# Start-up of the first layer: the last quarter of x transposed by VectorE and DMA instead of TensorE, with load order, unit order and one Strassen set adjusted

A Trainium2 kernel in Tile, reviewed for correctness before it was run.

## The reference

~~~python
import math
import jax, jax.numpy as jnp
from jax import lax
import numpy as np
D_MODEL = 2048
BATCH = 1
SEQ = 256
DEPTH = 2
POOL_WINDOWS = (2, 4, 8, 16)
N_POOL_GROUPS = len(POOL_WINDOWS)
POOL_GROUP_DIM = D_MODEL // N_POOL_GROUPS
HEAD_DIM = 128
N_HEADS = D_MODEL // HEAD_DIM
DILATED_BRANCHES = ((128, 1), (512, 4), (2048, 16))
ATTN_BLOCK = 128
D_FF = 128 * ((8 * D_MODEL // 3 + 127) // 128)
CONV_WIDTH = 3
N_A_LAYERS = DEPTH // 2
N_B_LAYERS = DEPTH - N_A_LAYERS
DEEPNORM_ALPHA = (2.0 * DEPTH) ** 0.25
DEEPNORM_BETA = (8.0 * DEPTH) ** -0.25
LN_EPS = 1e-5
NEG_INF = -1e30
kernel_name = "yoco_pool_dilated_attn_convffn_deepnorm"
def layer_norm(x, g, b):
    xf = x.astype(jnp.float32)
    mu = jnp.mean(xf, axis=-1, keepdims=True)
    var = jnp.mean(jnp.square(xf - mu), axis=-1, keepdims=True)
    y = (xf - mu) * lax.rsqrt(var + LN_EPS) * g.astype(jnp.float32) + b.astype(jnp.float32)
    return y.astype(x.dtype)
def pool_mixer(h, w_in, w_grp, scale, w_out):
    B_, S, D = h.shape
    p = (h @ w_in).reshape(B_, S, N_POOL_GROUPS, POOL_GROUP_DIM).astype(jnp.float32)
    cs = jnp.cumsum(p, axis=1)
    t = jnp.arange(S)
    outs = []
    for g, w in enumerate(POOL_WINDOWS):
        c = cs[:, :, g]
        lag = jnp.pad(c[:, :S - w], ((0, 0), (w, 0), (0, 0)))
        cnt = jnp.minimum(t + 1, w).astype(jnp.float32)[None, :, None]
        outs.append((c - lag) / cnt - p[:, :, g])
    pooled = jnp.stack(outs, axis=2).astype(h.dtype)
    mixed = jnp.einsum('bsgc,gcd->bsgd', pooled, w_grp).reshape(B_, S, D) * scale
    return mixed @ w_out
def _dilated_branch(q, k, v, window, dilation):
    B_, S, H, Dh = q.shape
    L = S // dilation
    wr = window // dilation
    assert wr <= ATTN_BLOCK
    N = B_ * dilation
    def to_res(a):
        return a.reshape(B_, L, dilation, H, Dh).transpose(0, 2, 3, 1, 4).reshape(N, H, L, Dh)
    nb = -(-L // ATTN_BLOCK)
    Lp = nb * ATTN_BLOCK
    qr = jnp.pad(to_res(q), ((0, 0), (0, 0), (0, Lp - L), (0, 0)))
    kr = jnp.pad(to_res(k), ((0, 0), (0, 0), (ATTN_BLOCK, Lp - L), (0, 0)))
    vr = jnp.pad(to_res(v), ((0, 0), (0, 0), (ATTN_BLOCK, Lp - L), (0, 0)))
    qb = qr.reshape(N, H, nb, ATTN_BLOCK, Dh)
    kb = kr.reshape(N, H, nb + 1, ATTN_BLOCK, Dh)
    vb = vr.reshape(N, H, nb + 1, ATTN_BLOCK, Dh)
    kw = jnp.concatenate([kb[:, :, :-1], kb[:, :, 1:]], axis=3)
    vw = jnp.concatenate([vb[:, :, :-1], vb[:, :, 1:]], axis=3)
    s = jnp.einsum('nhbqd,nhbkd->nhbqk', qb, kw).astype(jnp.float32) * (1.0 / math.sqrt(Dh))
    qi = jnp.arange(ATTN_BLOCK)[:, None]
    kj = jnp.arange(2 * ATTN_BLOCK)[None, :]
    dist = ATTN_BLOCK + qi - kj
    band = (dist >= 0) & (dist <= wr)
    key_pos = jnp.arange(nb)[:, None, None] * ATTN_BLOCK - ATTN_BLOCK + kj[None]
    mask = band[None] & (key_pos >= 0)
    s = jnp.where(mask, s, NEG_INF)
    m = jnp.max(s, axis=-1, keepdims=True)
    pr = jnp.exp(s - m)
    den = jnp.sum(pr, axis=-1)
    o = jnp.einsum('nhbqk,nhbkd->nhbqd', pr, vw.astype(jnp.float32)) / den[..., None]
    lse = m[..., 0] + jnp.log(den)
    o = o.reshape(N, H, Lp, Dh)[:, :, :L].reshape(B_, dilation, H, L, Dh)
    o = o.transpose(0, 3, 1, 2, 4).reshape(B_, S, H, Dh)
    lse = lse.reshape(N, H, Lp)[:, :, :L].reshape(B_, dilation, H, L)
    lse = lse.transpose(0, 3, 1, 2).reshape(B_, S, H)
    return o, lse
def dilated_attention(h, k, v, w_q, w_o):
    B_, S, _ = h.shape
    q = (h @ w_q).reshape(B_, S, N_HEADS, HEAD_DIM)
    outs, lses = [], []
    for window, dil in DILATED_BRANCHES:
        o, lse = _dilated_branch(q, k, v, window, dil)
        outs.append(o)
        lses.append(lse)
    wts = jax.nn.softmax(jnp.stack(lses, axis=0), axis=0)
    o = jnp.sum(wts[..., None] * jnp.stack(outs, axis=0), axis=0)
    return o.reshape(B_, S, D_MODEL).astype(h.dtype) @ w_o
def conv_ffn(h, w_up, conv_w, conv_b, w_down):
    S = h.shape[1]
    u = h @ w_up
    up = jnp.pad(u, ((0, 0), (CONV_WIDTH - 1, 0), (0, 0)))
    c = conv_b + up[:, 0:S] * conv_w[0]
    for j in range(1, CONV_WIDTH):
        c = c + up[:, j:j + S] * conv_w[j]
    gate, val = jnp.split(c, 2, axis=-1)
    return (jax.nn.silu(gate) * val) @ w_down
def setup_inputs(seed: int = 0) -> dict:
    key = jax.random.key(seed)
    ks = jax.random.split(key, 20)
    f32 = jnp.float32
    D, G, C, F = D_MODEL, N_POOL_GROUPS, POOL_GROUP_DIM, D_FF
    def nrm(k, shape, scale):
        return jax.random.normal(k, shape, f32) * scale
    return {
        "x": nrm(ks[0], (BATCH, SEQ, D), 1.0),
        "pool_w_in": nrm(ks[1], (N_A_LAYERS, D, D), D ** -0.5),
        "pool_w_grp": nrm(ks[2], (N_A_LAYERS, G, C, C), C ** -0.5),
        "pool_scale": 1.0 + nrm(ks[3], (N_A_LAYERS, D), 0.1),
        "pool_w_out": nrm(ks[4], (N_A_LAYERS, D, D), D ** -0.5 * DEEPNORM_BETA),
        "attn_w_q": nrm(ks[5], (N_B_LAYERS, D, D), D ** -0.5),
        "attn_w_o": nrm(ks[6], (N_B_LAYERS, D, D), D ** -0.5 * DEEPNORM_BETA),
        "shared_w_k": nrm(ks[7], (D, D), D ** -0.5),
        "shared_w_v": nrm(ks[8], (D, D), D ** -0.5 * DEEPNORM_BETA),
        "ffn_w_up": nrm(ks[9], (DEPTH, D, 2 * F), D ** -0.5 * DEEPNORM_BETA),
        "ffn_conv_w": nrm(ks[10], (DEPTH, CONV_WIDTH, 2 * F), CONV_WIDTH ** -0.5),
        "ffn_conv_b": nrm(ks[11], (DEPTH, 2 * F), 0.02),
        "ffn_w_down": nrm(ks[12], (DEPTH, F, D), F ** -0.5 * DEEPNORM_BETA),
        "ln1_g": 1.0 + nrm(ks[13], (DEPTH, D), 0.02),
        "ln1_b": nrm(ks[14], (DEPTH, D), 0.02),
        "ln2_g": 1.0 + nrm(ks[15], (DEPTH, D), 0.02),
        "ln2_b": nrm(ks[16], (DEPTH, D), 0.02),
    }
def reference(x, pool_w_in, pool_w_grp, pool_scale, pool_w_out, attn_w_q, attn_w_o,
              shared_w_k, shared_w_v, ffn_w_up, ffn_conv_w, ffn_conv_b, ffn_w_down,
              ln1_g, ln1_b, ln2_g, ln2_b):
    B_, S, _ = x.shape
    h = x
    k_shared = None
    v_shared = None
    for i in range(DEPTH):
        if i < N_A_LAYERS:
            mix = pool_mixer(h, pool_w_in[i], pool_w_grp[i], pool_scale[i], pool_w_out[i])
        else:
            if i == N_A_LAYERS:
                k_shared = (h @ shared_w_k).reshape(B_, S, N_HEADS, HEAD_DIM)
                v_shared = (h @ shared_w_v).reshape(B_, S, N_HEADS, HEAD_DIM)
            j = i - N_A_LAYERS
            mix = dilated_attention(h, k_shared, v_shared, attn_w_q[j], attn_w_o[j])
        h = layer_norm(DEEPNORM_ALPHA * h + mix, ln1_g[i], ln1_b[i])
        ff = conv_ffn(h, ffn_w_up[i], ffn_conv_w[i], ffn_conv_b[i], ffn_w_down[i])
        h = layer_norm(DEEPNORM_ALPHA * h + ff, ln2_g[i], ln2_b[i])
    return h
_drawn_inputs = setup_inputs
def setup_inputs(seed=0):
    import zlib
    import numpy as np
    out = dict(_drawn_inputs(seed))
    spreads = {}
    factors = {'ffn_conv_b': 8.0}
    for name, (base, spread) in spreads.items():
        noise = np.random.default_rng([zlib.crc32(name.encode()), seed]).standard_normal(out[name].shape)
        drawn = base * np.exp(spread * noise) if base else spread * noise
        out[name] = __import__('jax').numpy.asarray(drawn.astype(out[name].dtype))
    for name, factor in factors.items():
        out[name] = (out[name] * factor).astype(out[name].dtype)
    return out
~~~

## The kernel before

This version passed the check below.

Parts that the change does not touch are left out, as marked.

~~~python
import math
from contextlib import ExitStack
import concourse.bass as bass
import concourse.tile as tile
from concourse import mybir
from concourse._compat import with_exitstack
from concourse.masks import make_identity
F32 = mybir.dt.float32
F32R = mybir.dt.float32r
I32 = mybir.dt.int32
AF = mybir.ActivationFunctionType
OP = mybir.AluOpType
AX = mybir.AxisListType
D = 2048
T = 256
P = 128
NQ = 4
FF = 5504
NF = FF // P
ALPHA = 4.0 ** 0.25
EPS = 1e-5
SP_AHEAD = 3
WARM = 5
WARM2 = 2
LD_AHEAD = 5
NEG = -1e30
@with_exitstack
def trunk(ctx: ExitStack, tc: tile.TileContext, x, pool_w_in, pool_w_grp, pool_scale, pool_w_out,
# ... lines 29 to 31 left out
    V, A, PE = nc.vector, nc.scalar, nc.tensor
    ctx.enter_context(tc.manual_schedule())
    const = ctx.enter_context(tc.tile_pool(name="const", bufs=1))
    rawp = ctx.enter_context(tc.tile_pool(name="rawp", bufs=3))
    wp = ctx.enter_context(tc.tile_pool(name="wp", bufs=SP_AHEAD + 1))
    xcp = ctx.enter_context(tc.tile_pool(name="xcp", bufs=7))
    hp = ctx.enter_context(tc.tile_pool(name="hp", bufs=5))
    lnp = ctx.enter_context(tc.tile_pool(name="lnp", bufs=1))
    psp = ctx.enter_context(tc.tile_pool(name="psp", bufs=4, space=bass.MemoryType.PSUM))
    def pair(nm):
        return psp.tile([P, 2, 512], F32, name=nm, tag="ps")
# ... lines 43 to 56 left out
    raw, wh, wl = {}, {}, {}
    pending, before = [], {}
    def pieces(i, nk):
        return [slice(k, k + 1) for k in range(nk)] if i < 4 else [slice(0, nk)]
    def do_load(i, part=None):
# ... lines 62 to 65 left out
        if not part:
            raw[i] = rawp.tile([P, nk, n], F32, name=f"raw{i}", tag="raw")
        rows = src.rearrange("(k p) n -> p k n", p=P)
        ks = pieces(i, nk)
        for s in ks if part is None else ks[1:] if part else ks[:1]:
            nc.sync.dma_start(raw[i][:, s], rows[:, s])
    def do_split(i):
        if len(units[i]) > 3:
# ... lines 74 to 76 left out
        wh[i] = wp.tile(shape, F32R, name=f"wh{i}", tag="wh")
        wl[i] = wp.tile(shape, F32R, name=f"wl{i}", tag="wl")
        for j, s in enumerate(pieces(i, r.shape[1])):
            A.copy(wh[i][:, s], r[:, s])
            V.tensor_tensor(wl[i][:, s], r[:, s], wh[i][:, s].bitcast(F32), OP.subtract)
            if i == 0 and j == 0:
                x_quad(0, (1,))
    B1, B2, N1, N2 = slice(0, 4, 2), slice(1, 4, 2), slice(256, 512), slice(0, 256)
    def split_sums(i, kind):
        h = wh[i] = wp.tile([P, 4, 512], F32R, name=f"wh{i}", tag="wh")
        l = wl[i] = wp.tile([P, 4, 512], F32R, name=f"wl{i}", tag="wl")
# ... lines 88 to 102 left out
    def ahead(i):
        while state["loaded"] < min(len(units), i + LD_AHEAD + 1):
            do_load(state["loaded"])
            state["loaded"] += 1
        n = max(0, min(i - 1, SP_AHEAD) if i > 2 else 0)
# ... lines 108 to 110 left out
    def later(n, fn):
        if n == 0:
            fn()
        else:
            pending.append([n, fn])
    def run_units(upto):
        while state["done"] < upto:
            i = state["done"]
            ahead(i)
            for fn in before.pop(i, ()):
                fn()
            mm, post = units[i][1:3]
# ... lines 123 to 133 left out
    XW = T + 2
    def mm_quad(xq, ps, first, last, mode, mid):
# ... lines 136 to 157 left out
        return go
    def group(w, r0s, c0, ncol, xqs, post, mode="ab", mids=()):
        ps = []
        for j, (r0, nr) in enumerate(r0s):
            last = j == len(r0s) - 1
            units.append((w[r0:r0 + nr, c0:c0 + ncol],
                          mm_quad(xqs[j], ps, j == 0, last, mode, mids[j] if j < len(mids) else None),
                          (lambda: post(ps)) if last else None))
    def group_tm(w, r0s, c0, ncol, xqs, post, apart=False, seven=(), early=None):
# ... lines 167 to 169 left out
        def opened():
            t = pair("t")
            ps.append(t[:, 0, :])
            if not apart:
                ps.append(t[:, 1, :])
            if seven:
                t = pair("s")
                ps.extend([t[:, 0, :], t[:, 1, :]])
        opening, closing = (min(seven), max(seven)) if seven else (None, None)
        def mk_seven(kind, j):
            fst, fin, op, cl = j == 0, j == len(r0s) - 1, j == opening, j == closing
            def go(h, l):
# ... lines 182 to 194 left out
                for left, k0, n, b, half, opens, ends in prods:
                    to = ps[b][:, 256 * half:256 * half + 256]
                    for kk in range(2):
                        xh, xl, k = left(0, kk), left(1, kk), k0 + 2 * kk
                        PE.matmul(to, xh, h[:, k, n], start=opens and kk == 0, stop=False)
                        PE.matmul(to, xh, l[:, k, n], start=False, stop=False)
                        PE.matmul(to, xl, h[:, k, n], start=False, stop=ends and kk == 1)
            return go
        def go_t(h, l, q, t, j, to=None, c=slice(0, 512)):
            nk = h.shape[1]
            s = slice(t * P, t * P + P)
            to = ps[t] if to is None else to
            for k in range(nk):
                xh, xl = q[:, k, 0, s], q[:, k, 1, s]
                PE.matmul(to, xh, h[:, k, c], start=j == 0 and k == 0, stop=False)
                PE.matmul(to, xh, l[:, k, c], start=False, stop=False)
                PE.matmul(to, xl, h[:, k, c], start=False, stop=j == len(r0s) - 1 and k == nk - 1)
        def mk(j):
            def go(h, l):
                if j == 0:
                    opened()
                held.append((h, l, xqs[j]()))
                if not apart:
                    for t in range(2):
# ... lines 219 to 221 left out
                if j == len(r0s) - 1:
                    post(0, ps[0])
                    for half in range(2):
                        c = slice(256 * half, 256 * half + 256)
                        ps.append(bank("th"))
                        for i in range(j + 1):
                            go_t(*held[i], 1, i, ps[1 + half][:, :256], c)
                        post(1, ps[1 + half], half)
            return go
        def done():
            if not apart:
# ... lines 233 to 237 left out
                for y, z in ST.pop("onto", ()):
                    nc.gpsimd.dma_start(y, z, accum_op=OP.add)
        for j, (r0, nr) in enumerate(r0s):
            src = w[r0:r0 + nr, c0:c0 + ncol]
            if j in seven:
                end = None if j < closing else leave if j < len(r0s) - 1 else lambda: (leave(), done())
                units.append((src, mk_seven("a", j), None, "a"))
                units.append((None, mk_seven("b", j), end, "b"))
                continue
            units.append((src, mk(j), done if j == len(r0s) - 1 else None))
    def w4(nm):
        return lnp.tile([P, 4, T], F32, name=nm, tag="w4")
    def quad_tile(nm):
        return xcp.tile([P, 4, 2, XW], F32R, name=nm, tag="xc")
    def lo_part(dst, src, n):
        V.tensor_tensor(dst[:, 0:n, 1, :T], src, dst[:, 0:n, 0, :T].bitcast(F32), OP.subtract)
    def split_act(dst, src):
        n = src.shape[1]
        A.copy(dst[:, 0:n, 0, :T], src)
# ... lines 257 to 259 left out
    H, XC, XP, ST = {}, {}, {}, {}
    vec, cvec, gbx = [], [], {}
    ident = const.tile([P, P], F32, name="ident")
    onesd = const.tile([P, P], F32, name="onesd")
    ones4 = const.tile([P, P], F32R, name="ones4")
    epst = const.tile([P, 1], F32, name="epst")
    inv = const.tile([P, 1, 16], F32, name="inv")
    cnt = const.tile([P, 3, P], F32, name="cnt")
    negm = const.tile([P, 3, P], F32, name="negm")
    xsrcs = [lambda j=j: XC[j] for j in range(4)]
    psrcs = [lambda j=j: XP[j] for j in range(4)]
    def resid_last(c, first, lay, which, after):
# ... lines 272 to 295 left out
    def square(q, m):
        if m == 0:
            ST["sq"] = lnp.tile([P, 4, T], F32, name="sq", tag="sq")
        A.activation(ST["sq"][:, m:m + 2], H[q][:, m:m + 2], AF.Square)
    def fold(src, acc, nm, dt=F32):
        t2, t1 = ST["w4"][:, 0:2, :], ST["w4"][:, 2, :]
        V.tensor_tensor(t2, src[:, 0:2, :], src[:, 2:4, :], OP.add)
        if acc is None:
            t1 = lnp.tile([P, T], dt, name=nm, tag=nm[0])
# ... lines 305 to 316 left out
    def shift(s, first, lay, which):
# ... lines 318 to 321 left out
        else:
            cs = pools["ffn"].tile([P, 2, T], F32, name="cs", tag="xs", bufs=1)[:, 0:1, :]
# ... lines 324 to 340 left out
        def less(q):
            nc.gpsimd.dma_start(H[q], cb, accum_op=OP.add)
        later(1, one)
        later(2, two)
# ... lines 345 to 347 left out
    def xp(q, lay, which):
        g0 = 32 * which
        XP[q] = t = quad_tile("xp")
        for m in range(4):
            g = vec[lay][:, g0 + 4 * q + m:g0 + 4 * q + m + 1]
# ... lines 353 to 356 left out
    def chain(ps, lay, which, after):
        PE.matmul(ps[:, :T], onesd, ST["S"], start=True, stop=True)
        PE.matmul(ps[:, T:], onesd, ST["Q"], start=True, stop=True)
        rm = lnp.tile([P, 4, T], F32, name="rm", tag="sq")
# ... lines 361 to 372 left out
        def affine(q):
            XC[q] = quad_tile("xc")
            for m in range(4):
                j = 4 * q + m
                A.activation(H[q][:, m, :], H[q][:, m, :], AF.Identity,
                             scale=vec[lay][:, g0 + j:g0 + j + 1], bias=vec[lay][:, g0 + 16 + j:g0 + 17 + j])
            A.copy(XC[q][:, :, 0, :T], H[q])
        def lo(q):
            lo_part(XC[q], H[q], 4)
            if after is not None:
                later((8, 11, 14, 17)[q], lambda: after(q))
# ... lines 384 to 391 left out
    def norm_evac(ps, nb, dst):
        wgb = lnp.tile([P, 4, 2], F32, name="wgb", tag="wgb", bufs=2)
        for m, n, p in pairs(ps, nb):
            A.copy(wgb[:, m:m + n, :], p[:, :n, T:XW])
        for m0, n, p in pairs(ps, nb):
            V.tensor_tensor(dst(slice(m0, m0 + n)), p[:, :n, :T], ST["rs"].to_broadcast([P, n, T]), OP.mult)
            for m in range(m0, m0 + n):
                t = dst(m)
                V.scalar_tensor_tensor(t, ST["mr"], wgb[:, m, 0:1], t, op0=OP.mult, op1=OP.subtract)
                A.activation(t, t, AF.Identity, scale=-1.0, bias=wgb[:, m, 1:2])
    def turns(mark, n, nb):
        a, b = units[mark:mark + n], units[mark + n:mark + n + nb]
        units[mark:mark + n + nb] = a[:n - 1] + b[:1] + a[n - 1:] + b[1:]
# ... lines 405 to 408 left out
    PADW = 16
    pooled_q, mixed_q = {}, {}
    def pool_post(g):
        def post(ps):
# ... lines 413 to 418 left out
                if g < 3:
                    V.tensor_tensor(y, y, b[:, :, T:], OP.add)
            cur, lo, sh = p, 0, 1
            while sh < w:
                nxt = pp.tile([P, 4, PADW + T], F32, name="sw", tag="sw", bufs=2)
                V.tensor_tensor(nxt[:, :, lo + sh:], cur[:, :, lo + sh:], cur[:, :, lo:PADW + T - sh], OP.add)
                cur, lo, sh = nxt, lo + sh, 2 * sh
            po = pp.tile([P, 4, PADW + T], F32, name="po", tag="sw", bufs=2)[:, :, :T]
            n = w - 1
            e = pp.tile([P, 4, 16], F32, name="edge", tag="edge", bufs=2)
            V.tensor_tensor(e[:, :, :n], cur[:, :, PADW:PADW + n], inv[:, :, :n].to_broadcast([P, 4, n]), OP.mult)
            V.tensor_tensor(po[:, :, :n], e[:, :, :n], p[:, :, PADW:PADW + n], OP.subtract)
            V.scalar_tensor_tensor(po[:, :, n:], cur[:, :, PADW + n:], 1.0 / w, p[:, :, PADW + n:],
                                   op0=OP.mult, op1=OP.subtract)
            def two():
                pooled_q[g] = quad_tile("pooled")
                split_act(pooled_q[g], po)
            later(1, two)
        return post
    def grp_post(g):
        def post(ps):
            mixed_q[g] = t = quad_tile("mixed")
            for m in range(4):
                sc = vec[0][:, 64 + 4 * g + m:65 + 4 * g + m]
                A.activation(t[:, m, 0, :T], ps[m][:, :T], AF.Copy, scale=sc)
                V.scalar_tensor_tensor(t[:, m, 1, :T], ps[m][:, :T], sc, t[:, m, 0, :T].bitcast(F32),
                                       op0=OP.mult, op1=OP.subtract)
        return post
    XIN = {}
    def x_quad(q, halves=(0, 1)):
        xin = XIN
        if halves[0] == 0:
            H[q] = hp.tile([P, 4, T], F32, name="h", tag="h")
            XC[q] = quad_tile("xc")
        for half in halves:
            ps = bank("xT")
            for kk in range(2):
                for t in range(2):
                    k = 2 * half + kk
                    PE.transpose(ps[:, kk * T + t * P:kk * T + t * P + P], xin[q, t][:, k * P:(k + 1) * P], ident)
            pv2 = ps.rearrange("p (k t) -> p k t", k=2)
            s = slice(2 * half, 2 * half + 2)
            A.copy(XC[q][:, s, 0, :T], pv2)
            V.tensor_tensor(XC[q][:, s, 1, :T], pv2, XC[q][:, s, 0, :T].bitcast(F32), OP.subtract)
            before.setdefault(q, []).append(lambda s=s, pv2=pv2: A.copy(H[q][:, s, :], pv2))
    def add_in(g, mids=()):
        group(pool_w_in[0], rows4, 512 * g, 512, xsrcs, pool_post(g), mode="a" if g == 3 else "ab", mids=mids)
    def add_grp(g):
        group(pool_w_grp[0, g], [(0, 512)], 0, 512, [lambda: pooled_q[g]], grp_post(g), mode="a")
    marks = []
    add_in(3, mids=[lambda q=q: x_quad(q) for q in (1, 2, 3)])
    add_in(2)
    add_grp(3)
    add_in(1)
    add_grp(2)
    add_in(0)
    add_grp(1)
    mark = len(units)
    add_last(pool_w_out[0], [(512 * j, 512) for j in (3, 2, 1, 0)], [lambda j=j: mixed_q[j] for j in (3, 2, 1, 0)],
             True, 0, 0, after=lambda q: to_tokens(q))
    outs = units[mark:]
    del units[mark:]
    units.extend(outs[:2])
    add_grp(0)
    units.extend([outs[2], outs[4], outs[3]] + outs[5:])
    marks.append(len(units))
    def ffn(lay):
        w_up, w_dn = ffn_w_up[lay], ffn_w_down[lay]
        gq, gates, xs = {}, {}, {}
        chunks = [(0, 3), (3, 6), (6, 8), (8, 11)]
        every = (0, 1, 2, 3)
        sevens = {q: every for q in range(8)}
        sets = {0: "C", 1: "A", 2: "B", 3: "C", 4: "A", 5: "B", 6: "A", 7: "CB"[lay], 9: "A"}
        if lay == 1:
            sevens[9] = (0, 2)
        else:
            sevens[7] = (0, 1, 2)
        free, done = {}, {}
        def pads():
            u = pools["ffn"].tile([P, 4, 2 + T], F32, name="u", tag="t4")
            V.memset(u[:, :, 0:2], 0.0)
            return u
        def evac(ps, nb, mode):
            u = pads()
            if mode == "x":
                norm_evac(ps, nb, lambda m: u[:, m, 2:])
                return u
            for m, n, p in pairs(ps, nb):
                y = u[:, m:m + n, 2:]
                A.copy(y, p[:, :n, T:])
                V.tensor_tensor(y, y, p[:, :n, :T], OP.add)
            return u
        def conv(u, blk0, nb, then, quick=False):
            cv = cvec[lay]
            c = pools["ffn"].tile([P, 4, T], F32, name="c", tag="t4")
            for m in range(nb):
                j = blk0 + m
                A.activation(c[:, m, :], u[:, m, 2:], AF.Identity, scale=cv[:, 2, j:j + 1], bias=cv[:, 3, j:j + 1])
            def tap(i, to):
                for m in range(nb):
                    j = blk0 + m
                    A.activation(to[:, m, :], u[:, m, i:i + T], AF.Copy, scale=cv[:, i, j:j + 1])
                V.tensor_tensor(c[:, :nb], c[:, :nb], to[:, :nb], OP.add)
            def second():
                tap(1, pools["ffn"].tile([P, 4, T], F32, name="a", tag="t4"))
            def third():
                tap(0, u[:, :, 0:T])
                then(c)
            for n, fn in ((1, second), (2, third)):
                later(0 if quick else n, fn)
        def gate_post(q, nb, mode):
            def post(ps):
                later(2 if mode == "x" else 0, lambda: gate_chain(q, nb, mode, ps))
            return post
        def gate_chain(q, nb, mode, ps):
                u = evac(ps, nb, mode)
                def gated(c):
                    def three():
                        A.activation(c[:, :nb], c[:, :nb], AF.Silu)
                        gates[q] = c
                    later(1, three)
                later(1, lambda: conv(u, 4 * q, nb, gated))
        def left_sums(q, s):
            where = sets[q]
            fp = pools["ffn"]
            pool, tag = {"A": (lnp, "sq"), "B": (hp, "h"), "C": (fp, "xsc")}[where]
            two = pool.tile([P, 2, 2, 2, P], F32R, name="xs01", tag=tag, bufs=1 if where == "C" else None)
            def apart():
                return [lnp.tile([P, 2, P], F32R, name=f"xs3{nm}", tag=nm) for nm in ("S", "Q")]
            if where == "B":
                one = apart()
            else:
                one = fp.tile([P, 2, 2, P], F32R, name="xs2", tag="xs" if where == "A" else "xsd", bufs=1)
                one = [one[:, 0], one[:, 1]]
            if len(sevens[q]) < 4:
                own = apart()
            else:
# ... lines 556 to 558 left out
            f = pools["ffn"].tile([P, 4, 2 + T], F32, name="f", tag="t4")[:, :, :T]
# ... lines 560 to 577 left out
        def val_chain(q, nb, mode, ps):
            u = evac(ps, nb, mode)
            def valued(c):
                s = gates.pop(q)
                V.tensor_tensor(s[:, :nb], s[:, :nb], c[:, :nb], OP.mult)
                def three():
                    gq[q] = quad_tile("g")
                    split_act(gq[q], s[:, :nb])
                    if q in sevens:
                        left_sums(q, s)
                at(free.get(q, 0), three)
# ... lines 589 to 604 left out
        def weave(us, ks):
            items = []
            for k in ks:
                if len(k) > 3 and k[3] == "b":
                    items[-1].append(k)
                else:
                    items.append([k])
            ends = []
            def put(item):
                units.extend(item)
                ends.append(len(units) - 1)
            for i, u in enumerate(us):
                if len(items) == 2 and i % 2 == 0:
                    put(items[i // 2])
                units.append(u)
                if len(items) > 2 and i > 0:
                    put(items[i - 1])
            return ends
        def down(n, last):
# ... lines 624 to 628 left out
            for c in range(4):
                sv = {j: (lambda q=q: xs[q]) for j, q in enumerate(qs) if c in sevens.get(q, ())}
                group_tm(w_dn, rows, 512 * c, 512, srcs, tm_post(lay, n, c), apart=last and c == 3,
                         seven=sv, early=early_post(c, not last))
                groups.append(units[mark:])
                del units[mark:]
            return groups
# ... lines 636 to 652 left out
        if lay == 0:
            rows = [(512 * q, min(512, FF - 512 * q)) for q in (8, 9, 10)]
            add_last(w_dn, rows, [lambda q=q: gq[q] for q in (8, 9, 10)], False, 0, 1)
            turns(mark, 3, 3)
        else:
            groups = down(3, True)
            for g in groups:
                units.extend(g)
            turns(mark, len(groups[0]), len(groups[1]))
    HT = {}
    def to_tokens(q):
        if q == 0:
            ST["hb"] = hp.tile([P, 4, T], F32, name="hb", tag="h")
        hb = ST["hb"]
        hf = hb.rearrange("p m t -> p (m t)")
        V.transpose(hf.rearrange("p (t m c) -> p m t c", t=2, m=4), H[q].rearrange("p m (t c) -> p m t c", t=2))
        def to():
            HT[q] = hp.tile([P, 4, T], F32, name="ht", tag="h").rearrange("p a t -> p (a t)").rearrange(
                "p (t c) -> p t c", t=2)
            return HT[q].rearrange("p t c -> p (t c)")
        moves(hf, to)
    def moves(fr, to):
        fr = fr.rearrange("p (k b j) -> p b k j", k=8, b=4)
        dst = []
        def part(i, n):
            if i == 0:
                dst.append(to().rearrange("p (k a j) -> p a k j", k=8, a=4))
            for ab in range(i, i + n):
                a, b = ab // 4, ab % 4
                by = nc.sync if ab % 2 == 0 else nc.gpsimd
                by.dma_start(dst[0][32 * b:32 * b + 32, a], fr[32 * a:32 * a + 32, b])
        for k, (i, n) in enumerate(((0, 6), (6, 5), (11, 5))):
            later(k + 1, lambda i=i, n=n: part(i, n))
    def to_features(c):
        hb = hp.tile([P, 4, T], F32, name="hb", tag="h")
        hf = hb.rearrange("p m t -> p (m t)")
        V.transpose(hf.rearrange("p (m t c) -> p t m c", m=4, t=2), HT[c].rearrange("p t (m c) -> p t m c", m=4))
        def to():
            H[c] = hp.tile([P, 4, T], F32, name="h", tag="h")
            return H[c].rearrange("p m t -> p (m t)")
        moves(hf, to)
    def early_post(c, by_dma):
        def post(p16, p75):
# ... lines 696 to 712 left out
    def tm_post(lay, n, c):
        parts = [slice(0, 256), slice(256, 512)]
        first, last = n == 0, n == 3
        def post(t, ps, half=None):
# ... lines 717 to 730 left out
            if c == 0 and t == 0:
                ST["bn"] = lnp.tile([P, 2, 8, 6], F32, name="bn", tag="bn")
            for i in range(2) if half is None else (half,):
                V.bn_stats(ST["bn"][:, t, 2 * c + i, :], y[:, parts[i]])
            if c == 2 and t == 1:
                for nm, w in (("g", ln2_g), ("b", ln2_b)):
                    r = rawp.tile([P, 4, 512], F32, name=nm, tag="raw")
                    nc.sync.dma_start(r.rearrange("p a c -> p (a c)"), w[1:2, :].to_broadcast([P, D]))
                    ST[nm] = r
                later(2, early)
            if c == 3 and t == 0:
                finish0()
            if c == 3 and half == 1:
                finish1()
        def store(by, cc, t, c=slice(0, 512)):
            by.dma_start(out[0, t * P:(t + 1) * P, 512 * cc:512 * cc + 512][:, c], HT[cc][:, t, c])
        def early():
            for t in range(2):
# ... lines 749 to 751 left out
        def finish0():
            mv = lnp.tile([P, 6], F32, name="mv", tag="mv", bufs=2)
# ... lines 754 to 760 left out
            w = lnp.tile([P, 2, 512], F32, name="w", tag="sq")
            for cc in range(2):
                A.activation(z[cc], z[cc], AF.Copy, scale=mv[:, 3:4])
                V.scalar_tensor_tensor(w[:, cc, :], g[cc], mv[:, 4:5], b[cc], op0=OP.mult, op1=OP.add)
                nc.gpsimd.dma_start(z[cc], w[:, cc, :], accum_op=OP.add)
            V.scalar_tensor_tensor(z[3], z[3], mv[:, 3:4], b[3], op0=OP.mult, op1=OP.add)
            store(nc.sync, 3, 0)
            t = w4("w2")[:, 0:2, :].rearrange("p a n -> p (a n)")
            V.scalar_tensor_tensor(t, g[2], mv[:, 4:5], b[2], op0=OP.mult, op1=OP.add)
            V.scalar_tensor_tensor(z[2], z[2], mv[:, 3:4], t, op0=OP.mult, op1=OP.add)
            for cc in (2, 0, 1):
                store(nc.sync, cc, 0)
        def finish1():
            mv = lnp.tile([P, 6], F32, name="mv", tag="mv", bufs=2)
# ... lines 775 to 790 left out
            for cc in range(2):
                V.scalar_tensor_tensor(z[cc], z[cc], mv[:, 3:4], ps[cc], op0=OP.mult, op1=OP.add)
                store((nc.sync, nc.scalar)[cc], cc, 1)
            for by, c in zip((nc.sync, nc.scalar), parts):
                V.scalar_tensor_tensor(z[2][:, c], z[2][:, c], mv[:, 3:4], ps[2][:, c], op0=OP.mult, op1=OP.add)
                store(by, 2, 1, c)
        return post
    ffn(0)
    marks.append(len(units))
    scale = 1.0 / math.sqrt(P)
    qk, pr, oq, pT, vts = {}, {}, {}, {}, {}
    def v_tile(c):
        if c not in vts:
            vts[c] = pools["attn"].tile([P, 2, 512], F32, name="vt", tag="vt")
# ... lines 805 to 826 left out
    def v_sums(q, then):
# ... lines 828 to 830 left out
        f = ap.tile([P, 4, T], F32, name="f", tag="k")
# ... lines 832 to 836 left out
        def rest():
            if q < 3:
                t = quad_tile("xsum")
                vsums[q] = [[t[:, i, hl, :T].rearrange("p (k t) -> p k t", k=2) for hl in range(2)] for i in range(4)]
                split_act(t, f)
                then()
                return
            w = w4("vs0").bitcast(F32R)
            z = ap.tile([P, 2, T], F32R, name="vs3", tag="vs3")
            vs = [[w[:, 0], w[:, 1]], [z[:, 0], z[:, 1]]]
            vs.append([lnp.tile([P, T], F32R, name=f"vs{nm}", tag=nm) for nm in ("S", "Q")])
            vs.append([w[:, 2], w[:, 3]])
            for i, v in enumerate(vs):
                A.copy(v[0], f[:, i])
# ... lines 851 to 855 left out
    def qk_post(nm, hq):
        def post(ps):
            later(2 if hq == 0 and nm == "k" else 0, lambda: evac(ps))
        def evac(ps):
            ap = pools["attn"]
            o = ap.tile([P, 4, T], F32, name=nm, tag=nm)
# ... lines 862 to 880 left out
    def scores(hq, ms):
        ap = pools["attn"]
        both = pair("s")
        two = ap.tile([P, 2, 3, P], F32, name="p", tag="p", bufs=2)
        mx = ap.tile([P, 6, 2], F32, name="mx", tag="mx", bufs=2)
# ... lines 886 to 909 left out
    def blocks(hq, ms):
        two = pr.pop((hq, ms[0]))
        b = hp.tile([P, 6 * P], F32, name="pb", tag="h")
        V.transpose(b, two.rearrange("p h s k -> p (h s k)"))
        pool, tag = (pools["attn"], "pT") if ms[0] == 0 else (lnp, "sq")
        t = pool.tile([P, 2, 3 * P], F32, name="pTs", tag=tag)
        for m in ms:
            pT[hq, m] = t[:, m % 2]
        to = t.rearrange("p h s -> p (h s)").rearrange("p (k a j) -> p a k j", k=6, a=4)
        fr = b.rearrange("p (k b j) -> p b k j", k=6, b=4)
        def move():
            for i in range(4):
                for j in range(4):
                    by = nc.sync if i < 2 else nc.gpsimd
                    by.dma_start(to[32 * j:32 * j + 32, i], fr[32 * i:32 * i + 32, j])
        later(1, move)
    def outputs(hq, ms):
        if ms[0] == 0:
            oq[hq] = quad_tile("o")
        vt = vts[hq]
        last = hq == 3 and ms[0] == 2
        both = None if last else pair("o")
        for m in ms:
            hd = slice(m * P, (m + 1) * P)
            ps = bank("o") if last else both[:, m % 2, :]
            t = pT.pop((hq, m))
            PE.matmul(ps[:, :T], vt[:, 0, hd], t[:, :T], start=True, stop=False)
            PE.matmul(ps[:, P:T], vt[:, 1, hd], t[:, T:], start=False, stop=True)
            if last:
                hi = oq[hq][:, m, 0, :T]
                A.copy(hi, ps[:, :T])
                V.tensor_tensor(oq[hq][:, m, 1, :T], ps[:, :T], hi.bitcast(F32), OP.subtract)
        if not last:
            o = oq[hq][:, ms[0]:ms[0] + 2]
            A.copy(o[:, :, 0, :T], both[:, :, :T])
            V.tensor_tensor(o[:, :, 1, :T], both[:, :, :T], o[:, :, 0, :T].bitcast(F32), OP.subtract)
    def v_group(hq):
        js = (0, 1, 2, 3)
        seven = {0: (), 1: (1, 2, 3), 2: (1, 2, 3), 3: (3,)}[hq]
        group_tm(shared_w_v, rows4, 512 * hq, 512, xsrcs, v_post(hq),
                 seven={j: (lambda j=j: vsums[j]) for j in js if j in seven}, early=v_early(hq))
    for hq in range(4):
        x0 = hq == 0
        group(shared_w_k, rows4, 512 * hq, 512, psrcs if x0 else xsrcs, qk_post("k", hq), mode="x" if x0 else "ab")
        if hq == 1:
            v_group(hq)
        group(attn_w_q[0], rows4, 512 * hq, 512, xsrcs, qk_post("q", hq))
        if hq != 1:
            v_group(hq)
    add_last(attn_w_o[0], rows4, [lambda j=j: oq[j] for j in range(4)], True, 1, 0, after=to_tokens)
    marks.append(len(units))
    ffn(1)
    marks.append(len(units))
    with tc.tile_pool(name="start", bufs=1) as stp:
        one1 = stp.tile([P, P], F32, name="one1")
        for q in range(NQ):
            for t in range(2):
                XIN[q, t] = stp.tile([P, 512], F32, name=f"xin{q}{t}")
            halves = [slice(0, 256), slice(256, 512)] if q == 0 else [slice(0, 512)]
            for i, h in enumerate(halves):
                for t in range(2):
                    nc.sync.dma_start(XIN[q, t][:, h], x[0, t * P:(t + 1) * P, 512 * q:512 * q + 512][:, h])
                if q == 0:
                    do_load(0, i)
            if q in (1, 2):
                do_load(q)
            if q < 3:
                state["loaded"] = q + 1
            if q == 0:
                make_identity(nc, ident)
                V.memset(one1, 1.0)
                warm = bank("warm")
                for i in range(WARM):
                    PE.matmul(warm[:, :P], one1, one1, start=True, stop=True)
        V.memset(onesd, 1.0 / D)
        A.activation(ones4, one1, AF.Copy, scale=4.0 / D)
        V.memset(epst, EPS)
        for c in range(16):
            nc.gpsimd.memset(inv[:, :, c:c + 1], 1.0 / (c + 1))
        x_quad(0, (0,))
        warm = bank("warm")
        for i in range(WARM2):
            PE.matmul(warm[:, :P], one1, one1, start=True, stop=True)
        run_units(3)
    with tc.tile_pool(name="pool", bufs=1) as pp:
        pools["pool"] = pp
        pools["pb"] = [pp.tile([P, 4, PADW + T], F32, name=f"pb{i}") for i in range(2)]
        for b in pools["pb"]:
            V.memset(b[:, :, :PADW], 0.0)
        vrow, crow = [], []
        for l in range(2):
            n = 80 if l == 0 else 64
            r = pp.tile([80, P], F32, name=f"vrow{l}")
            for j, w in enumerate((ln1_g, ln1_b, ln2_g, ln2_b)):
                nc.gpsimd.dma_start(r[16 * j:16 * j + 16], w[l].rearrange("(k p) -> k p", p=P))
            if l == 0:
                nc.gpsimd.dma_start(r[64:80], pool_scale[0].rearrange("(k p) -> k p", p=P))
            vrow.append((r, n))
            cr = pp.tile([2 * NF, 4, P], F32, name=f"crow{l}")
            nc.gpsimd.dma_start(cr[:, 0:3, :], ffn_conv_w[l].rearrange("j (k p) -> k j p", p=P))
            nc.gpsimd.dma_start(cr[:, 3, :], ffn_conv_b[l].rearrange("(k p) -> k p", p=P))
            crow.append(cr)
        def late_consts(l):
            r, n = vrow[l]
            ps = bank("vT")
            PE.transpose(ps[:, :n], r[:n], ident[:n, :n])
            t = const.tile([P, 80], F32, name=f"vec{l}")
            A.copy(t[:, :n], ps[:, :n])
            vec.append(t)
            for which in ((0, 1) if l == 0 else (0,)):
                gx = const.tile([P, 16, 2, 2], F32R, name=f"gb{l}{which}")
                gb = t[:, 32 * which:32 * which + 32].rearrange("p (s k) -> p k s", s=2)
                A.copy(gx[:, :, 0, :], gb)
                V.tensor_tensor(gx[:, :, 1, :], gb, gx[:, :, 0, :].bitcast(F32), OP.subtract)
                gbx[l, which] = gx
            ps = bank("cT")
            for j in range(4):
                PE.transpose(ps[:, 128 * j:128 * j + 2 * NF], crow[l][:, j, :], ident[:2 * NF, :2 * NF])
            t = const.tile([P, 4, 2 * NF], F32, name=f"cv{l}")
            A.copy(t, ps.rearrange("p (j c) -> p j c", j=4)[:, :, :2 * NF])
            cvec.append(t)
        def masks(i):
            both = lnp.tile([P, 4, T], F32, name="dist", tag="sq")
            dist, fm = (both[:, j, :P] for j in range(2))
            two = w4("idist")
            idist, im = (two[:, j, :P].bitcast(I32) for j in range(2))
            nc.gpsimd.iota(dist, pattern=[[-1, P]], base=P * (i == 1), channel_multiplier=1,
                           allow_small_or_imprecise_dtypes=True)
            cn = cnt[:, i, :]
            V.tensor_copy(idist, dist)
            V.tensor_scalar(cn, dist, float(P), None, op0=OP.is_le)
            for dil in (4, 16):
                V.tensor_scalar(im, idist, dil - 1, None, op0=OP.bitwise_and)
                V.tensor_copy(fm, im)
                V.scalar_tensor_tensor(cn, fm, 0.0, cn, op0=OP.is_equal, op1=OP.add)
            V.scalar_tensor_tensor(cn, dist, 0.0, cn, op0=OP.is_ge, op1=OP.mult)
            V.tensor_scalar(negm[:, i, :], cn, 0.0, NEG, op0=OP.is_equal, op1=OP.mult)
            if i == 0:
                for t in (cnt, negm):
                    A.copy(t[:, 2, :], t[:, 0, :])
        for i in range(2):
            later(9 + i, lambda i=i: masks(i))
        later(2, lambda: late_consts(0))
        later(4, lambda: late_consts(1))
        run_units(marks[0])
    with tc.tile_pool(name="ffn0", bufs=4) as fp:
        pools["ffn"] = fp
        run_units(marks[1])
    with tc.tile_pool(name="attn", bufs=1) as ap:
        pools["attn"] = ap
        run_units(marks[2])
    with tc.tile_pool(name="ffn1", bufs=4) as fp:
        pools["ffn"] = fp
        run_units(marks[3])
_INS = ["x", "pool_w_in", "pool_w_grp", "pool_scale", "pool_w_out", "attn_w_q", "attn_w_o", "shared_w_k",
        "shared_w_v", "ffn_w_up", "ffn_conv_w", "ffn_conv_b", "ffn_w_down", "ln1_g", "ln1_b", "ln2_g", "ln2_b"]
_OUTS = [((1, 256, 2048), "float32")]
def kernel(**inputs):
    import numpy as _np
    import concourse.bacc as _bacc
    import concourse.tile as _tile
    from concourse import mybir as _mybir
    from concourse.bass_utils import run_bass_kernel_spmd as _run
    nc = _bacc.Bacc("TRN2", target_bir_lowering=False, num_devices=1)
    arrays, args = {}, []
    for name in _INS:
        a = _np.ascontiguousarray(inputs[name])
        arrays[f"in_{name}_dram"] = a
        args.append(nc.dram_tensor(f"in_{name}_dram", a.shape, _mybir.dt.from_np(a.dtype), kind="ExternalInput").ap())
    for i, (shape, dtype) in enumerate(_OUTS):
        dt = _mybir.dt.from_np(_np.dtype(dtype))
        args.append(nc.dram_tensor(f"out_{i}_dram", shape, dt, kind="ExternalOutput").ap())
    with _tile.TileContext(nc) as tc:
        trunk(tc, *args)
    r = _run(nc, [arrays], core_ids=[0])
    got = tuple(r.results[0][f"out_{i}_dram"] for i in range(len(_OUTS)))
    return got[0]
~~~

## The change

The version takes the PE transposes of the last quarter of `x` off the critical start. `x_moved(3)` transposes 32x32 blocks on VectorE, and sixteen DMAs carry the blocks to their partitions, straight into `H[3]`. To cover that latency, the first unit of the second input group runs before the last unit of the first group, and the transposes of the first layer's constants, `late_consts(0)`, move one unit later so that PSUM still fits. In the first FFN layer, row block 7 now uses the seven-product form for all four output columns.

~~~diff
--- before.py
+++ after.py
@@ -460,15 +460,27 @@
             s = slice(2 * half, 2 * half + 2)
             A.copy(XC[q][:, s, 0, :T], pv2)
             V.tensor_tensor(XC[q][:, s, 1, :T], pv2, XC[q][:, s, 0, :T].bitcast(F32), OP.subtract)
             before.setdefault(q, []).append(lambda s=s, pv2=pv2: A.copy(H[q][:, s, :], pv2))
+    def x_moved(q):
+        XC[q], H[q] = quad_tile("xc"), hp.tile([P, 4, T], F32, name="h", tag="h")
+        hb = hp.tile([P, 4, T], F32, name="hb", tag="h").rearrange("p m t -> p (m t)")
+        V.transpose(hb.rearrange("p (m t c) -> p t m c", m=4, t=2), X3.rearrange("p t (m c) -> p t m c", m=4))
+        fr = hb.rearrange("p (k b j) -> p b k j", k=8, b=4)
+        to = H[q].rearrange("p m t -> p (m t)").rearrange("p (k a j) -> p a k j", k=8, a=4)
+        for a in range(4):
+            for b in range(4):
+                by = nc.sync if b % 2 == 0 else nc.gpsimd
+                by.dma_start(to[32 * b:32 * b + 32, a], fr[32 * a:32 * a + 32, b])
+        before.setdefault(4, []).append(lambda: split_act(XC[q], H[q]))
     def add_in(g, mids=()):
         group(pool_w_in[0], rows4, 512 * g, 512, xsrcs, pool_post(g), mode="a" if g == 3 else "ab", mids=mids)
     def add_grp(g):
         group(pool_w_grp[0, g], [(0, 512)], 0, 512, [lambda: pooled_q[g]], grp_post(g), mode="a")
     marks = []
-    add_in(3, mids=[lambda q=q: x_quad(q) for q in (1, 2, 3)])
+    add_in(3, mids=[lambda q=q: x_quad(q) for q in (1, 2)])
     add_in(2)
+    turns(0, 4, 4)
     add_grp(3)
     add_in(1)
     add_grp(2)
     add_in(0)
@@ -490,10 +502,8 @@
         sevens = {q: every for q in range(8)}
         sets = {0: "C", 1: "A", 2: "B", 3: "C", 4: "A", 5: "B", 6: "A", 7: "CB"[lay], 9: "A"}
         if lay == 1:
             sevens[9] = (0, 2)
-        else:
-            sevens[7] = (0, 1, 2)
         free, done = {}, {}
         def pads():
             u = pools["ffn"].tile([P, 4, 2 + T], F32, name="u", tag="t4")
             V.memset(u[:, :, 0:2], 0.0)
@@ -961,19 +971,20 @@
     ffn(1)
     marks.append(len(units))
     with tc.tile_pool(name="start", bufs=1) as stp:
         one1 = stp.tile([P, P], F32, name="one1")
+        X3 = stp.tile([P, 2, 512], F32, name="xin3")
         for q in range(NQ):
             for t in range(2):
-                XIN[q, t] = stp.tile([P, 512], F32, name=f"xin{q}{t}")
+                XIN[q, t] = X3[:, t, :] if q == 3 else stp.tile([P, 512], F32, name=f"xin{q}{t}")
             halves = [slice(0, 256), slice(256, 512)] if q == 0 else [slice(0, 512)]
             for i, h in enumerate(halves):
                 for t in range(2):
                     nc.sync.dma_start(XIN[q, t][:, h], x[0, t * P:(t + 1) * P, 512 * q:512 * q + 512][:, h])
                 if q == 0:
                     do_load(0, i)
-            if q in (1, 2):
-                do_load(q)
+            if q in (1, 3):
+                do_load((q + 1) // 2)
             if q < 3:
                 state["loaded"] = q + 1
             if q == 0:
                 make_identity(nc, ident)
@@ -985,8 +996,9 @@
         A.activation(ones4, one1, AF.Copy, scale=4.0 / D)
         V.memset(epst, EPS)
         for c in range(16):
             nc.gpsimd.memset(inv[:, :, c:c + 1], 1.0 / (c + 1))
+        before.setdefault(2, []).append(lambda: x_moved(3))
         x_quad(0, (0,))
         warm = bank("warm")
         for i in range(WARM2):
             PE.matmul(warm[:, :P], one1, one1, start=True, stop=True)
@@ -1048,9 +1060,9 @@
                 for t in (cnt, negm):
                     A.copy(t[:, 2, :], t[:, 0, :])
         for i in range(2):
             later(9 + i, lambda i=i: masks(i))
-        later(2, lambda: late_consts(0))
+        later(3, lambda: late_consts(0))
         later(4, lambda: late_consts(1))
         run_units(marks[0])
     with tc.tile_pool(name="ffn0", bufs=4) as fp:
         pools["ffn"] = fp
~~~

## The check

The check is the build for the chip, then a run in the instruction-level simulator with its race detector on. The run must end, and the outputs must be finite and agree with the reference within bounds. The ways it can end:

A. it passes
B. a data race: two accesses to the same memory (SBUF, PSUM or DRAM) that nothing orders, a PSUM bank conflict among them
C. a semaphore race: a wait that different increments can meet, or an increment or clear that is not ordered with a wait and can change what the wait sees
D. deadlock or hang: instructions wait on each other for ever, whether the build finds the cycle, the simulator stops, or the run times out
E. NaN or inf turns up in an output or on the way
F. wrong values: finite, but they differ from the reference by more than the check allows
G. a read of memory that was never written or still holds another tile's data, or an access out of bounds
H. the build refuses the kernel: no space, an operand or instruction that the hardware rules do not allow, or a check of the builder such as low-precision accumulation
I. the chip stops the program with an error

## The review, before the run

**Unit order.** `turns(0, 4, 4)` gives a0 a1 a2 b0 a3 b1 b2 b3. `mids` now holds `x_quad(1)` and `x_quad(2)`, run inside units 0 and 1, so `XC[1]` and `XC[2]` exist for units 1 and 2. b0, at index 3, needs only `XC[0]`. a3, at index 4, needs `XC[3]`, which `before[4]` splits just ahead of it. `x_moved` runs in `before[2]`, still inside `run_units(3)`, so `X3` is read before the "start" pool closes.

**Loads.** `do_load((q + 1) // 2)` loads 1 at q=1 and 2 at q=3. `state["loaded"]` ends at 3, so none is skipped or doubled. `X3` precedes weight 2 on the sync queue.

**Layout.** The `V.transpose` views match `to_features` exactly, with `X3` holding `[P, 2, 512]` as `HT[c]` does. VectorE transposes only within 32x32 blocks (Trainium skill, "VectorE: DVE Perf Modes"), and the DMAs do the rest. `to[32b:32b+32, a]` receives `fr[32a:32a+32, b]`, the rule in `moves`. The 16 pairs cover 4 partition bands by 4 values of a, each 8x32 elements, which is all of `H[3]`. The F32 bytes are only moved.

**PSUM.** There are four pair slots over eight banks. Group a holds two. The two `xT` tiles of `x_quad(2)` are freed by the `H[2]` copies in `before[2]`, and b0 takes two at unit 3. Group a posts at the end of unit 4. `later(3, late_consts(0))`, registered before unit 3, fires at unit 5, when b holds two slots and `vT` and `cT` take the others. With the old count of 2 it would fire at unit 4, perhaps before a's post. `late_consts(1)` fires at unit 6, after the earlier copies. `vec[0]` is first needed at unit 8.

**Slots.** Tag "h" has five: `H[0..3]` plus `hb`, exactly full. Tag "xc" has seven: four `XC` plus pooled tiles. `pb`, `sw` and `edge` see a's chain one unit later, still before b's post at unit 7.

**Queue order (least trust).** At `before[2]` the sync queue already holds the loads of units 6 and 7. With `bufs=3` these wait for the splits of units 3 and 4, which are emitted only at `ahead(3)`. So the sync half of the moves waits for later ACT and VectorE work.

By data alone this is not a cycle. Splits 3 to 5 need `raw[3..5]` and the matmuls of units 0 and 1. Splits 6 and 7, emitted before the `XC[3]` split, need `raw[6]` and `raw[7]`, which precede the moves, and the matmuls of units 2 and 3.

The delicate point is the first-write order of tag "h": `hb` (VectorE), `H[3]` (sync), then `H[2]` (ACT), because `x_moved` stands before the `H[2]` copies in `before[2]`. Suppose the builder holds the `H[2]` copy until the first sync move is placed, and keeps ACT in strict order. Then split 3 waits behind `H[2]`, `raw[6]` waits for split 3, and the move waits for `raw[6]`. Five free slots and the independent gpsimd writes of `H[3]` make this escapable, but no visible line closes it.

**`sevens[7]`.** All four columns now take the seven-product path in layer 0. Blocks 0 and 3 already use set "C" with `every`, and `(leave(), done())` at the last row already runs for all four columns. The S and Q tiles are no longer taken here. The `else` branch of `own` is hidden, but other blocks already run it.

**Races and numerics.** All accesses go through tracked tiles, and the moves write disjoint regions. `split_act(XC[q], H[q])` follows the moves by dependency. Only a small rounding change comes from the extra seven-product block. No new uninitialised columns are read.

Chances: A 0.65, B 0.03, C 0.02, D 0.18, E 0.01, F 0.04, G 0.03, H 0.03, I 0.01.

Forecast: A

## The result

The version deadlocked.

~~~text
DeadlockException: Deadlock detected!
Tile raw6_257 (needed by I-258, InstDMACopy from kernel.py::71) is waiting for a slot of tag 'raw' of pool 'rawp' (bufs=3); all of that tag's slots are held by raw3_163, raw4_168, raw5_170.
Tile dist_971 (needed by I-973, InstIota from kernel.py::1048) is waiting for a slot of tag 'sq' of pool 'lnp' (bufs=1); all of that tag's slots are held by dist_918.
If the tiles on a line above must be live at the same time, raise bufs= for their tag or give some of them another tag.
  line 1094, in kernel: with _tile.TileContext(nc) as tc:
~~~

## Why

**What the builder printed.** The load of `raw6` is waiting for a slot of tag `raw`, and the three slots are held by `raw3`, `raw4` and `raw5`. In code order the holders come first. `ahead(0)` loads up to unit 5, since `i + LD_AHEAD + 1` is 6, so it emits `raw3` to `raw5`. `ahead(1)` emits `raw6` and `ahead(2)` emits `raw7`.

`raw3` is given back once split 3 has read it, and split 3 belongs to `ahead(3)`. This follows from `n`, which is 0 up to unit 2 and 2 at unit 3. A load waiting for a later split is normal here: LD_AHEAD and `bufs=3` did not change, and the earlier version passed. What needs explaining is why split 3 was never placed.

**What blocks split 3.** `before[2]` runs after `ahead(2)` and before `ahead(3)`. The new line `before.setdefault(2, []).append(lambda: x_moved(3))` registers `x_moved` before `run_units(3)`. The two `H[2]` copies are appended to the same list only when `x_quad(2)` runs, in unit 1. So the first writes of tag "h" after `H[1]` come in this code order:

1. `hb`, by `V.transpose`.
2. `H[3]`, by the move with a=0, b=0. `by = nc.sync if b % 2 == 0 else nc.gpsimd` puts it on the sync queue, behind `raw6` and `raw7`.
3. `H[2]`, by `A.copy(H[q][:, s, :], pv2)` on ScalarE.

Tile gives the slots of one tag in the code order of first writes. The cycle closes as follows:

- the `H[2]` copy waits for the first write of `H[3]`;
- that move stands behind the load of `raw6` on sync;
- `raw6` waits for split 3 to release `raw3`;
- split 3's `A.copy` stands behind the `H[2]` copy on ScalarE.

Slots are not short: `H[0]`, `H[1]`, `hb`, `H[3]` and `H[2]` fill exactly five. That would explain why the message has no line for tag "h".

In the earlier version `x_quad(3)` left the `H[3]` copies to `before[3]`. All of these first writes were then on ScalarE in order, and none waited on sync work at or after `raw6`.

**The second line.** `dist_918` is the tile of `masks(0)`, and `dist_971`, later in code, is that of `masks(1)`. Tag `sq` has one slot, and releasing it needs VectorE work that comes after split 3. This is a consequence of the stall.

**Repair (not run).** Put `x_moved` after the `H[2]` copies. Drop the early registration and append it from the second mid, after `x_quad(2)`:
`lambda: (x_quad(2), before.setdefault(2, []).append(lambda: x_moved(3)))`.
It still runs inside `run_units(3)`, so `X3` is alive. The `H[2]` copies then depend on nothing on sync at or after `raw6`. Splits 3 and 4 can follow, then `raw6`, `raw7` and the moves. By this reading it removes the cycle and does not merely silence the check.

Following the message and raising `rawp` to 4 would only move the wait to `raw7`, which also stands before the moves. By this count five slots would be needed, at 8 KiB per partition each.

The `sevens[7]` change, `late_consts`, the load order of `raw2` and `turns(0, 4, 4)` are not links in this cycle.

**Not settled.** The message never names `H[2]` or `H[3]`, so that link rests on the slot rule, on ScalarE and sync keeping code order under `tc.manual_schedule()`, and on elimination: no other visible work ahead of split 3 depends on sync work at or after `raw6`. GpSimd reached the iota of `masks(1)`, although half of the moves are issued from it earlier in code. Whether those moves were placed or passed over is not shown. If they were placed, the first link would need the builder to hold `H[2]` for the sync move itself. Whether the repaired version passes the rest of the check is not known.

## On a chip

The build stopped, so no program exists that could run on a chip. By the code, `H[2]` and `H[3]` have no data dependence and five slots suffice, so the stall comes from the builder's order of slots and queues. No run on a chip is shown.

## The review in hindsight

The review described this very cycle and still chose A, with D at 0.18. It wrote: "Suppose the builder holds the `H[2]` copy until the first sync move is placed, and keeps ACT in strict order. Then split 3 waits behind `H[2]`, `raw[6]` waits for split 3, and the move waits for `raw[6]`."

The step that went wrong is the next one: "Five free slots and the independent gpsimd writes of `H[3]` make this escapable, but no visible line closes it." Free slots do not help against an order of first writes. The first write of `H[3]` in code is a=0, b=0, which `by = nc.sync if b % 2 == 0 else nc.gpsimd` sends to sync. That the builder holds to this order was treated as a supposition, though it is how slots are given out.

"By data alone this is not a cycle" was true but not the test that decides. The count of loads already on sync, units 6 and 7, was right. An open suspicion that no line closed was turned into a pass.

## What to carry to other kernels

When a tile's first write moves to another queue, list the first writes of its tag in code order, with the queue of each. A tile written later in code can be held back by an earlier one whose writer is stuck, even when slots are free. Then check what stands ahead of that writer: prefetch loads that wait for a slot can be the link back. The waiter the tool names may be only one link, so raising its `bufs` may just move the wait to the next load.
